# A change to a kernel

A Trainium2 kernel in raw Bass. Each change is traced through the code before it is run; then its result is given, and at the end why.

## The inputs

From the reference program:

~~~python
D_MODEL = 1024
BATCH = 1
SEQ = 256
DEPTH = 2
DEC_BATCH = 8
DEC_SEQ = 8
PAST_LEN = 2048
PAGE_SIZE = 128
D_MIX = D_MODEL
D_ATTN = D_MIX // 2
D_HG = D_MIX // 4
D_CONV = D_MIX - D_ATTN - D_HG
HEAD_DIM = 64
N_HEADS = D_ATTN // HEAD_DIM
N_KV_HEADS = 2
D_KV = N_KV_HEADS * HEAD_DIM
WINDOW = 128
ROPE_THETA = 10000.0
HG_DV = 64
HG_HEADS = D_HG // HG_DV
HG_DK = 64
D_FORGET = HG_HEADS * HG_DK
HG_CHUNK = 64
CONV_WIDTH = 3
D_IN = D_ATTN + 2 * D_KV + 2 * D_FORGET + 2 * D_HG + 3 * D_CONV
D_FF = 2816
FFN_RES_WEIGHT = 0.5
N_SUB = 3
RMS_EPS = 1e-6
NEG_BIG = -1e30
kernel_name = 'hymba_hgrn2_swa_conv_macaron_step'
F32 = jnp.float32
_drawn_inputs = setup_inputs
def setup_inputs(seed: int = 0) -> dict:
    key = jax.random.key(seed)
    ks = jax.random.split(key, 24)
    def nrm(k, shape, s):
        return jax.random.normal(k, shape, F32) * s
    win_buf = min(WINDOW, PAST_LEN)
    return {
        'x_prompt': nrm(ks[0], (BATCH, SEQ, D_MODEL), 1.0),
        'x_sample': nrm(ks[1], (DEC_BATCH, DEC_SEQ, D_MODEL), 1.0),
        'cache_k_win': nrm(ks[2], (DEPTH, DEC_BATCH, win_buf, N_KV_HEADS, HEAD_DIM), 1.0),
        'cache_v_win': nrm(ks[3], (DEPTH, DEC_BATCH, win_buf, N_KV_HEADS, HEAD_DIM), 1.0),
        'state_hgrn': nrm(ks[4], (DEPTH, DEC_BATCH, HG_HEADS, HG_DK, HG_DV), 0.5),
        'state_conv': nrm(ks[5], (DEPTH, DEC_BATCH, CONV_WIDTH - 1, D_CONV), 1.0),
        'c_prompt': nrm(ks[6], (BATCH, D_MODEL), 1.0),
        'c_sample': nrm(ks[7], (DEC_BATCH, D_MODEL), 1.0),
        'ada_w': nrm(ks[8], (DEPTH, D_MODEL, N_SUB * 3 * D_MODEL), 0.5 * D_MODEL ** -0.5),
        'ada_b': nrm(ks[9], (DEPTH, N_SUB * 3 * D_MODEL), 0.01),
        'norm_pre': 1.0 + nrm(ks[10], (DEPTH, N_SUB, D_MODEL), 0.05),
        'norm_post': 1.0 + nrm(ks[11], (DEPTH, N_SUB, D_MODEL), 0.05),
        'ffn_w_in': nrm(ks[12], (DEPTH, 2, D_MODEL, 2 * D_FF), D_MODEL ** -0.5),
        'ffn_w_out': nrm(ks[13], (DEPTH, 2, D_FF, D_MODEL), D_FF ** -0.5),
        'mix_w_in': nrm(ks[14], (DEPTH, D_MODEL, D_IN), D_MODEL ** -0.5),
        'mix_w_out': nrm(ks[15], (DEPTH, D_MIX, D_MODEL), D_MIX ** -0.5),
        'attn_sinks': nrm(ks[16], (DEPTH, N_HEADS), 0.5),
        'hgrn_lower_bounds': nrm(ks[17], (DEPTH, D_FORGET), 0.5),
        'hgrn_gnorm': 1.0 + nrm(ks[18], (DEPTH, HG_DV), 0.05),
        'conv_w': nrm(ks[19], (DEPTH, CONV_WIDTH, D_CONV), CONV_WIDTH ** -0.5),
    }
def setup_inputs(seed=0):
    import zlib
    import numpy as np
    out = dict(_drawn_inputs(seed))
    spreads = {}
    factors = {}
    for name, (base, spread) in spreads.items():
        noise = np.random.default_rng([zlib.crc32(name.encode()), seed]).standard_normal(out[name].shape)
        drawn = base * np.exp(spread * noise) if base else spread * noise
        out[name] = __import__('jax').numpy.asarray(drawn.astype(out[name].dtype))
    for name, factor in factors.items():
        out[name] = (out[name] * factor).astype(out[name].dtype)
    return out
~~~

## The kernel

This version passes the check below. Parts that the changes do not touch are left out, as marked.

~~~python
from contextlib import ExitStack
import numpy as np
import concourse.bass as bass
from concourse import mybir
F32 = mybir.dt.float32
F32R = mybir.dt.float32r
ACT = mybir.ActivationFunctionType
ALU = mybir.AluOpType
AX = mybir.AxisListType
P = 128
D = 1024
KT = D // P
DEPTH = 2
TP, NB, TS = 256, 8, 8
T = TP + NB * TS
NS = 1 + NB
DFF = 2816
FT = DFF // P
NH, NKV, HD, WIN = 8, 2, 64, 128
NG = NH // NKV
# ... lines 21 to 26 left out
IT_IN, IT_OUT, IT_MI, IT_MO = 11, 4, 5, 2
W_IN, W_OUT = KT * 256, (FT // 2) * 256
OFF_F0I = 0
OFF_F0O = OFF_F0I + IT_IN
OFF_MI = OFF_F0O + IT_OUT
OFF_MO = OFF_MI + IT_MI
OFF_F1I = OFF_MO + IT_MO
OFF_F1O = OFF_F1I + IT_IN
ITS = OFF_F1O + IT_OUT
# ... lines 36 to 42 left out
AT_GAP, AT_OUT, AT_FFN = {0: 16, 2: 40, 3: 56}, 24, {2: 32, 3: 48}
# ... lines 44 to 51 left out
Z_F, Z_Q, Z_I, Z_K, Z_V, Z_A, Z_CC, Z_CH, Z_G, Z_B = 0, 2, 4, 6, 7, 8, 12, 14, 16, 18
# ... lines 53 to 55 left out
NL = len(LEVELS)
NLS = 4
CH = 64
USED = [l * ITS + o for l in range(DEPTH) for o in (OFF_F0O + IT_OUT - 1, OFF_MO + IT_MO - 1, OFF_F1O + IT_OUT - 1)]
C_ID, C_ROT, C_ONE, C_BD, C_SEL = 0, 128, 256, 384, 512
# ... lines 61 to 67 left out
NC_ = C_RS + T
R_AB, R_PRE, R_POST, R_SINK, R_SINKS, R_GN, R_CW = 0, 72, 96, 120, 128, 130, 131
NR = 137
ACT_CHAIN = 7
POOL_CHAIN = 10
# ... lines 73 to 114 left out
def trunk(nc, A, O):
    ctx = ExitStack()
    with ctx:
        def sb(name, shape, dt=F32):
            return ctx.enter_context(nc.sbuf_tensor(name, shape, dt))
        def sem(name):
            return ctx.enter_context(nc.semaphore(name))
# ... lines 122 to 128 left out
        split = sb("split", [P, 4, W_OUT])
        ada = sb("ada", [P, 2, 1024])
        cst = sb("cst", [P, NC_])
# ... lines 132 to 145 left out
        dec = sb("dec", [P, 2, 12])
        mx = sb("mx1", [P, 20])
        den = sb("den", [P, 20])
        with ExitStack() as ffn_scope:
            hmh = ffn_scope.enter_context(nc.sbuf_tensor("hmh", [P, KT, T], F32R))
            hml = ffn_scope.enter_context(nc.sbuf_tensor("hml", [P, KT, T], F32R))
# ... lines 152 to 158 left out
        s0 = sb("s0", [P, 2, NB, 64])
        big = sb("big", [P, 4920])
        PS = ctx.enter_context(nc.psum_tensor("PS", [P, 8, 512], F32))
# ... lines 162 to 166 left out
        kk, bb, eb = yf[:, 0:640], yf[:, 640:1280], yf[:, 1280:1920]
# ... lines 168 to 174 left out
        ktok = kt_.rearrange("p (a b) -> p a b", a=3)
        LV = big[:, 0:3840].rearrange("p (l a t) -> p l (a t)", l=6, a=2)
        DS = tail[:, :, 0:512].rearrange("p s (c a v) -> p s c a v", c=2, a=2)
        vm = big[0:64, 1032:3080].rearrange("p (h b v) -> p h b v", h=4, b=NB)
        SC0 = big[:, 0:8 * 129].rearrange("p (h k) -> p h k", h=8)
        wt = [split[:, 2 * n:2 * n + 2, W_IN:W_OUT] for n in (0, 1)]
        SC1 = [w[:, :, 0:514].rearrange("p s (t k) -> p s t k", t=2) for w in wt]
        SS = [w[:, :, 514:707] for w in wt]
        va = big[:, 3860:4244].rearrange("p (a b) -> p a b", a=3)
        up = big[:, 4244:4920].rearrange("p (a t) -> p a t", a=2)
        PT = yf[:, 0:2048].rearrange("p (s t) -> p s t", s=4)
        qs = tail[:, 1, 512:768].rearrange("p (b r) -> p b r", b=NB)
        PT0 = sf[:, 0:1024].rearrange("p (s t) -> p s t", s=2)
        PC = yf[:, 2048:2560]
        PN = sf[0:64, 1536:2048]
        ident = cst[:, C_ID:C_ID + P]
        rotm = cst[:, C_ROT:C_ROT + P]
        ones = cst[:, C_ONE:C_ONE + P]
        bd = cst[:, C_BD:C_BD + P]
# ... lines 194 to 251 left out
        s_out = sem("s_out")
        s_st = sem("s_st")
        s_rt0 = sem("s_rt0")
        s_ach = sem("s_ach")
        s_dch = sem("s_dch")
        s_pch = sem("s_pch")
        s_held = sem("s_held")
        s_pch2 = sem("s_pch2")
# ... lines 260 to 266 stand in the diff
        MIN_ = A["m_in"].rearrange("l u p n -> (l u) p n")
        MOUT = A["m_out"].rearrange("l u p n -> (l u) p n")
        ADA = A["ada_w"]
        class Chain:
            def __init__(self, eng, s, per_layer):
                self.eng, self.s, self.per, self.base, self.n = eng, s, per_layer, 0, 0
            def mark(self, ins):
                self.n += 1
# ... lines 275 to 278 left out
            def link(self, ins):
                self.wait(self.mark(ins))
        def by_seq(t, k0, n):
            return t[:, k0:k0 + n, 1:NS].unsqueeze(3).to_broadcast([P, n, NB, TS])
        def seq(t):
            return t[:, :, TP:T].rearrange("p k (b t) -> p k b t", t=TS)
        def hold(eng):
            eng.sem_inc(s_held, 1)
        block = ctx.enter_context(nc.Block())
        @block.sync
        def _(sp):
            sp.dma_start(cT[:, :, 0:NS], A["c"]).then_inc(s_load, 16)
            sp.dma_start(cst[:, 0:C_COS], A["cst"][:, 0:C_COS]).then_inc(s_load, 16)
# ... lines 292 to 294 left out
            def piece(p):
                if HOMES[p] in taken:
                    sp.wait_ge(s_part, taken[HOMES[p]] + 2)
                taken[HOMES[p]] = p
                for half in (0, 1):
                    sp.dma_start(home(p)[half], ADA[p, :, 1024 * half:1024 * (half + 1)]).then_inc(s_ada[p % LANDS], 16)
            def weights(g, slot, src, width):
                sp.wait_ge(s_hi[slot], g + 1)
                sp.wait_ge(s_lo[slot], g + 1)
                sp.dma_start(raw[:, slot, 0:width], src).then_inc(s_raw[slot], 16)
# ... lines 305 to 309 left out
            def ffn_in(l, f, off):
                def both(it):
                    for slot in (0, 1):
                        weights(l * ITS + off + it, slot, WIN_[(l * 2 + f) * 2 * IT_IN + it * 2 + slot], W_IN)
                n = 3 * l + 2 * f
                if n == 0:
                    both(1)
                    sp.wait_ge(s_p0, 7)
                    piece(0)
                    sp.wait_ge(s_p0, 8)
                    for p in (1, 3, 5, 2):
                        piece(p)
                    for it in range(2, IT_IN):
                        both(it)
# ... lines 324 to 330 stand in the diff
                            piece(p)
                    if n == 3:
                        free_ffn((l - 1) * ITS + OFF_F1O + IT_OUT - 1, AT_GAP[2])
                    ahead = 8 if n in AT_FFN else 0
                    for it in range(1, ahead + 1):
                        piece(AT_FFN[n] + it - 1)
                        both(it)
                    hold(sp)
                    with sp.Fori(ahead + 1, IT_IN) as it:
                        both(it)
# ... lines 341 to 347 left out
            def ffn_out(l, f, off, p0):
                for it in range(IT_OUT):
                    for slot in (0, 1):
                        weights(l * ITS + off + it, slot, WOUT[(l * 2 + f) * 2 * IT_OUT + it * 2 + slot], W_OUT)
                    if it == 1 and p0 is not None:
                        sp.wait_ge(s_used[1], l * ITS + off + 1)
                        for p in range(p0, p0 + 3):
                            piece(p)
            for l in range(DEPTH):
                ffn_in(l, 0, OFF_F0I)
                ffn_out(l, 0, OFF_F0O, AT_GAP[3 * l])
                for it in range(IT_MI):
                    for slot in (0, 1):
                        weights(l * ITS + OFF_MI + it, slot, MIN_[l * 2 * IT_MI + it * 2 + slot], W_IN)
                    if it == 0:
                        free_ffn(l * ITS + OFF_F0O + IT_OUT - 1, AT_GAP[3 * l])
                        sp.wait_ge(s_part, AT_GAP[3 * l] + 9)
                        sp.dma_start(kc[:, :, 0:WIN], A["k"][l]).then_inc(s_cache, 16)
                        sp.dma_start(vc[:], A["v"][l]).then_inc(s_cache, 16)
                        sp.dma_start(s0[:], A["s"][l]).then_inc(s_cache, 16)
                def out_weights(it):
                    for slot in (0, 1):
                        weights(l * ITS + OFF_MO + it, slot, MOUT[l * 2 * IT_MO + it * 2 + slot], W_IN)
# ... lines 371 to 380 stand in the diff
                sp.wait_ge(ev["dss"], l + 1)
                for e in (0, 1):
                    sp.dma_start(O["sp"][l, e],
                                  DS[64 * e:64 * e + 64, 1, 1, :, 64 * e:64 * e + 64]).then_inc(s_st, 16)
                sp.wait_ge(ev["s0n"], l + 1)
                sp.dma_start(O["ss"][l], s0[:]).then_inc(s_out, 16)
                sp.wait_ge(ev["qk"], l + 1)
                sp.dma_start(O["kp"][l], z[:, Z_K, P:TP]).then_inc(s_out, 16)
                sp.dma_start(O["ks"][l], kc[:, :, TS:WIN + TS]).then_inc(s_out, 16)
                sp.dma_start(O["vp"][l], va[:, 1, :]).then_inc(s_out, 16)
                sp.dma_start(O["vs"][l, 0:WIN - TS], vc[TS:WIN, :, :]).then_inc(s_out, 16)
                sp.dma_start(O["vn"][l], va[0:64, 2, :]).then_inc(s_out, 16)
# ... lines 393 to 401 left out
        def _(pe):
            mm = nc.tensor.matmul
# ... lines 404 to 447 left out
            def y_stats(n, bank):
# ... lines 449 to 451 left out
                mm(PS[:, bank, 0:T], ones, sq[:, 1, :], start=False, stop=True).then_inc(s_pst, 1)
            def ffn_in(l, f, off):
                n = 3 * l + 2 * f
                def body(it, done=None, pieces=(), norm=None):
                    g = l * ITS + off + it
                    split_ready(0, g)
                    pe.wait_ge(s_gread, (2 * l + f) * IT_IN + it + 1)
# ... lines 459 to 464 left out
                    pe.wait_ge(s_uread, (2 * l + f) * IT_IN + it + 1)
# ... lines 466 to 483 left out
            def ffn_out(l, f, off):
                pe.wait_ge(s_hl, (2 * l + f) * IT_IN + (FT // 2 + 1) // 2 + 1)
                hold(pe)
                for it in range(IT_OUT):
                    g = l * ITS + off + it
                    bank = 2 * (it % 2)
                    if it == 0:
                        pe.wait_ge(s_gread, (2 * l + f + 1) * IT_IN + 1)
                    if it == 1:
                        pe.wait_ge(s_uread, (2 * l + f + 1) * IT_IN + 1)
# ... lines 494 to 533 left out
            def mixer(l):
# ... lines 535 to 537 left out
                def grams(n):
                    a, cp = groups[n]
                    bank = 2 - 2 * (n % 2)
# ... lines 541 to 543 left out
                    for i, lv in enumerate(LEVELS[:NL if cp < 2 else NLS]):
                        for c in members(cp):
                            for e in (0, 1):
                                rows = slice(64 * e, 64 * e + 64)
                                col = a * T + c * CH
# ... lines 549 to 558 left out
                def levels(n):
# ... lines 560 to 562 left out
                    top = NL if cp < 2 else NLS
                    for i in range(top):
                        for c in members(cp):
                            bank, col = place(a, c)
                            rows = slice(64 * (c % 2), 64 * (c % 2) + 64)
# ... lines 568 to 573 left out
                def unit(u):
                    if u:
                        pe.wait_ge(ev["un"], 6 * l + u)
                    hold(pe)
                    if u < 2:
                        rows = slice(64 * u, 64 * u + 64)
                        for b in range(NB):
                            q = qs[rows, b, :]
                            p0, c0 = 32 * (b % 4), 192 * (b // 4)
                            mm(PS[p0:p0 + 32, 6, c0:c0 + WIN], q, kc[rows, b, 0:WIN], start=True, stop=True)
                            last = mm(PS[p0:p0 + 32, 6, c0 + WIN:c0 + 192], q, kc[rows, :, WIN:WIN + TS],
                                      start=True, stop=True)
                    else:
                        n, s = (u - 2) // 2, (u - 2) % 2
                        rows = slice(64 * n, 64 * n + 64)
                        for t in (0, 1):
                            last = mm(PS[:, 6, t * 256:(t + 1) * 256], z[rows, Z_A + 2 * s + t, P:TP],
                                      z[rows, Z_K, 0:TP], start=True, stop=True)
                    last.then_inc(ev["us"], 1)
                pe.wait_ge(ev["kh"], l + 1)
                pe.wait_ge(ev["sn"], 3 * l + 3)
# ... lines 595 to 602 left out
                pe.wait_ge(ev["rp"], 3 * l + 3)
# ... lines 604 to 607 left out
                for n in range(6):
# ... lines 609 to 611 left out
                    if n == 4:
                        for c2 in (0, 1):
                            for b in (0, 1):
                                for c in (0, 1):
                                    rows = slice(64 * c, 64 * c + 64)
                                    last = mm(PS[:, 2 + c, c2 * 256 + b * P:c2 * 256 + (b + 1) * P],
                                              ktok[rows, c2, b * P:(b + 1) * P], vtok[rows, c2, b * P:(b + 1) * P],
                                              start=True, stop=True)
                        last.then_inc(ev["ds"], 1)
                    if n < 5:
                        unit(n + 1)
                for t in range(NG):
                    for n in (0, 1):
                        rows = slice(64 * n, 64 * n + 64)
# ... lines 626 to 631 stand in the diff
                for c in (1, 2, 3):
                    d = c - 1
                    for a in (0, 1):
                        bank, at = place(a, c)
                        last = mm(PS[:, bank, at:at + CH], DS[:, d // 2, d % 2, a, :],
# ... lines 637 to 719 stand in the diff
            def started(slot, k):
                if k == 0:
                    split_ready(slot, 0)
                pe.wait_ge(s_hml, k + 1)
                for t in (0, 1):
                    last = mm3(PS[:, 2 * slot + t, 0:T], slot, k * 256 + t * P, hmh[:, k, :], hml[:, k, :],
                               k == 0, k == KT - 1)
                if k == KT - 1:
# ... lines 728 to 754 left out
            for l in range(DEPTH):
# ... lines 756 to 759 left out
                for it in range(IT_MI):
# ... lines 761 to 773 left out
                    if it == 4:
                        pe.wait_ge(ev["sn"], 3 * l + 2)
# ... lines 776 to 782 left out
                    if it == 3:
                        pe.wait_ge(ev["sn"], 3 * l + 1)
                        rotated((Z_A + 1, Z_A + 2))
                mixer(l)
                for it in range(IT_MO):
                    g = l * ITS + OFF_MO + it
                    split_ready(0, g)
                    if it == 0:
                        pe.wait_ge(ev["mixl"], 4 * (l + 1))
# ... lines 792 to 807 left out
        def _(act):
            a_ = nc.scalar.activation
            ch = Chain(act, s_ach, ACT_CHAIN)
            def hi_split(slot, g, width):
                act.wait_ge(s_raw[slot], 16 * (g + 1))
                act.wait_ge(s_used[slot], g + 1)
                a_(WHI[:, slot, 0:width], raw[:, slot, 0:width], ACT.Copy).then_inc(s_hi[slot], 1)
            def ada_copy(c):
                act.wait_ge(s_part, PIECES * (c + 1) + 1)
                act.wait_ge(s_adt, c + 1)
                a_(adp[:], PS[:, 6 + c % 2, :], ACT.Copy).then_inc(s_adp, 1)
# ... lines 819 to 833 left out
            def feed(done, m, a, b):
# ... lines 835 to 839 left out
                a_(hmh[:, a:b, TP:T], sq[:, a:b, TP:T], ACT.Copy).then_inc(s_hmh, 1)
# ... lines 841 to 850 left out
            def squares(k, bank, pair_, m):
                n = pair_ // 4
                act.wait_ge(s_acc, pair_ + 1)
                if pair_ % 4 == 0:
                    act.wait_ge(ev["gs"], n + 2)
                if pair_ % 4 < 3:
                    a_(sq[:, 0:2, :], PS[:, bank:bank + 2, 0:T], ACT.Square).then_inc(s_sqd, 1)
                    gated(k, bank, m)
                else:
                    act.wait_ge(s_half, n + 1)
                    a_(sq[:, 0, :], PS[:, bank, 0:T], ACT.Square).then_inc(s_sqd, 1)
                    gated(k, bank, m)
                    act.wait_ge(s_used[1], USED[n] + 2)
                    a_(sq[:, 1, :], PS[:, bank + 1, 0:T], ACT.Square).then_inc(s_last, 1)
                gated(k + 1, bank + 1, m)
                return a_(y[:, k:k + 2, TP:T], PS[:, bank:bank + 2, TP:T], ACT.Copy)
            def ffn_in(l, f, off, turns):
                silu_set()
                def body(it, width):
# ... lines 870 to 879 left out
                    a_(hh[:, it * 2:it * 2 + 2, :], hf, ACT.Copy).then_inc(s_hh, 1)
# ... lines 881 to 894 left out
            def forget(l, it):
# ... lines 896 to 899 left out
                if it == 2:
                    act.wait_ge(ev["itp"], l + 1)
                    a_(vtok[:, 0:2, :], PS[:, 4, 0:512], ACT.Copy)
                    a_(vtok[0:64, 2, :], PS[0:64, 5, 0:256], ACT.Copy).then_inc(ev["it"], 1)
                    act.wait_ge(ev["d0"], 2 * l + 1)
                    a_(LV[:, 0:3, :], LV[:, 0:3, :], ACT.Exp).then_inc(ev["e0"], 1)
                    a_(eb, bb, ACT.Exp).then_inc(ev["eb"], 1)
# ... lines 907 to 911 left out
                if it == 4:
                    act.wait_ge(ev["vtp"], l + 1)
                    a_(va[:, 0:2, :], PS[:, 5, 0:256], ACT.Copy)
                    a_(va[0:64, 2, :], PS[0:64, 5, 256:384], ACT.Copy).then_inc(ev["vt"], 1)
            def mixer(l):
                def exps(tiles, at):
                    for i, t in enumerate(tiles):
                        last = a_(t, t, ACT.Exp, bias=mx[:, at + i:at + i + 1], accum_out=den[:, at + i:at + i + 1])
                    return last
                act.wait_ge(ev["ktp"], l + 1)
                a_(ktok[:, 0:2, :], PS[:, 4, 0:512], ACT.Copy)
# ... lines 923 to 964 stand in the diff
            silu_set()
            a_(cT[:, :, 0:NS], cT[:, :, 0:NS], ACT.Silu).then_inc(s_c, 1)
            act.wait_ge(ev["lbd"], 1)
            exp_set()
            a_(lbt[:, 0:DEPTH, :], lbt[:, 0:DEPTH, :], ACT.Exp).then_inc(ev["lbe"], 1)
            act.wait_ge(s_xin, 16)
            for k in range(KT):
                a_(sq[:, k, :], x[:, k, :], ACT.Square).then_inc(s_sqx, 1)
            hi_split(0, 0, W_IN)
# ... lines 974 to 977 left out
            def first_copy(k):
# ... lines 979 to 981 left out
                a_(adps[k % 2], PS[:, 6 + k % 2, 0:256], ACT.Copy).then_inc(s_a0, 1)
# ... lines 983 to 1044 left out
        def _(dve):
            v = nc.vector
            tt, ts, stt = v.tensor_tensor, v.tensor_scalar, v.scalar_tensor_tensor
            ch = Chain(dve, s_dch, 0)
            def lo_split(slot, g, width):
                dve.wait_ge(s_hi[slot], g + 2)
                tt(WLO[:, slot, 0:width], raw[:, slot, 0:width], WHI[:, slot, 0:width].bitcast(F32),
                   ALU.subtract).then_inc(s_lo[slot], 1)
            def mod_out(pair_):
                dve.wait_ge(s_adt, pair_ + 2)
                src = PS[:, 6 + pair_ % 2, :].rearrange("p (i g s) -> p g i s", i=4, g=4)
                for h in (0, 1):
# ... lines 1057 to 1060 left out
                    tt(out, src[:, 2 * h:2 * h + 2, :, 0:NS], b, ALU.add).then_inc(s_mod, 1)
# ... lines 1062 to 1071 left out
            def normed(a, b):
                tt(sq[:, a:b, :], x[:, a:b, :], rst[:].unsqueeze(1).to_broadcast([P, b - a, T]),
                   ALU.mult).then_inc(s_mt, 1)
            def samples(a, b):
                return sq[:, a:b, TP:T].rearrange("p k (b t) -> p k b t", t=TS)
            def shifted(done, m, a, b):
                dve.wait_ge(s_mt, done + 1)
                ch.link(tt(samples(a, b), samples(a, b), by_seq(mod[m], 16 + a, b - a), ALU.mult))
                tt(samples(a, b), samples(a, b), by_seq(mod[m], 8 + a, b - a), ALU.add).then_inc(s_ms, 1)
# ... lines 1081 to 1159 left out
            def ffn_out(l, f, off, m, sub, n):
# ... lines 1161 to 1165 left out
                if f == 0 or l < DEPTH - 1:
                    scale_ready(m, par).then_inc(ev["gs"], 1)
                else:
                    dve.sem_inc(ev["gs"], 1)
                dve.wait_ge(ev["gs"], n + 2)
# ... lines 1171 to 1182 left out
            def forget(l, it):
# ... lines 1184 to 1203 left out
                if it in (1, 2):
# ... lines 1205 to 1212 left out
                    stt(w, w, -1.0, w, ALU.mult, ALU.min).then_inc(ev["d0"], 1)
# ... lines 1214 to 1223 left out
                if it == 3:
                    dve.wait_ge(ev["eb"], l + 1)
                    e3 = eb.rearrange("p (a t) -> p a t", a=2)
                    v.tensor_copy(dec[:, :, 0:4], e3[:, :, CH - 1:TP:CH])
                    v.tensor_copy(dec[:, :, 4:12], e3[:, :, TP + TS - 1:T:TS]).then_inc(ev["dec"], 1)
            def sines(l, r):
                w = 2 if r < 2 else 1
                dve.wait_ge(ev["rot"], 3 * l + r + 1)
                if r == 2:
                    dve.wait_ge(ev["rp"], 3 * l + 1)
                tt(tail[:, r % 2, 0:w * T].rearrange("p (n t) -> p n t", n=w), PS[:, 4:4 + w, 0:T],
                   sinT.unsqueeze(1).to_broadcast([P, w, T]), ALU.mult).then_inc(ev["sn"], 1)
            def mixer(l):
                def masked(n):
                    rows, w = (slice(0, P), NL) if n % 3 < 2 else (slice(0, 64), NLS)
# ... lines 1239 to 1241 left out
                    for e in (0, 1):
                        tt(am[n % 2][rows, e, 0:w * CH], PS[rows, 2 - 2 * (n % 2) + e, 0:w * CH], gram[rows, 0:w * CH],
                           ALU.mult).then_inc(ev["am"], 1)
                def unit(u):
                    dve.wait_ge(ev["us"], 6 * l + u + 1)
                    if u < 2:
                        stt(SS[u][:, :, 0:192], PS[:, 6, 0:384].rearrange("p (g k) -> p g k", g=2), SCALE,
                            msks, ALU.mult, ALU.add).then_inc(ev["un"], 1)
                    else:
                        n, s = (u - 2) // 2, (u - 2) % 2
                        stt(SC1[n][:, s, :, 0:256], PS[:, 6, :].rearrange("p (t k) -> p t k", t=2), SCALE,
                            mskp.unsqueeze(1).to_broadcast([P, 2, 256]), ALU.mult, ALU.add).then_inc(ev["un"], 1)
                def top(n):
                    dve.wait_ge(ev["un"], 6 * l + 2 * n + 4)
                    v.tensor_reduce(mx[:, 8 + 4 * n:12 + 4 * n].rearrange("p (s t) -> p s t", s=2), SC1[n], AX.X,
                                    ALU.max, negate=True).then_inc(ev["ex"], 1)
# ... lines 1258 to 1263 left out
                dve.wait_ge(ev["rp"], 3 * l + 3)
# ... lines 1265 to 1268 left out
                unit(1)
                dve.wait_ge(ev["un"], 6 * l + 2)
                for n in (0, 1):
                    last = v.tensor_reduce(mx[:, 16 + 2 * n:18 + 2 * n], SS[n], AX.X, ALU.max, negate=True)
                last.then_inc(ev["sex"], 1)
                masked(3)
                unit(2)
                masked(4)
                unit(3)
                masked(5)
# ... lines 1279 to 1295 stand in the diff
                        last = stt(d[:, a, :], b[:, a, :], dec[:, a, c:c + 1], d[:, a, :], ALU.mult, ALU.add)
# ... lines 1297 to 1304 stand in the diff
                    stt(SC0[:, 4 * n:4 * n + 4, 0:P], PS[:, n, :].rearrange("p (h k) -> p h k", h=4), SCALE,
                        mskp[:, 128:256].unsqueeze(1).to_broadcast([P, 4, P]), ALU.mult, ALU.add)\
                        .then_inc(ev["scd"], 1)
                dve.wait_ge(ev["scd"], 2 * (l + 1))
                v.tensor_reduce(mx[:, 0:8], SC0, AX.X, ALU.max, negate=True).then_inc(ev["ex"], 1)
# ... lines 1310 to 1324 stand in the diff
                    last = tt(s0[:, a], s0[:, a], PS[:, 2 + a, :].rearrange("p (b v) -> p b v", v=64), ALU.add)
                last.then_inc(ev["s0n"], 1)
                dve.wait_ge(ev["exd"], 4 * l + 4)
                ch.link(v.reciprocal(den[:, 0:8], den[:, 0:8]))
                tt(SC0[:, :, 0:P], SC0[:, :, 0:P], den[:, 0:8].unsqueeze(2).to_broadcast([P, 8, P]),
                   ALU.mult).then_inc(ev["exn"], 1)
                zo, zr = z[:, Z_Q:Z_Q + 2, :], z[:, Z_I:Z_I + 2, :]
                dve.wait_ge(ev["orr"], l + 1)
                ch.link(stt(zo, zo, par[:, R_GN:R_GN + 1], zr, ALU.mult, ALU.mult))
                tt(zo, zo, z[:, Z_G:Z_G + 2, :], ALU.mult).then_inc(ev["og"], 1)
# ... lines 1335 to 1351 stand in the diff
            for d in range(1, DEPTH):
                ch2.link(tt(lbt[:, 2, :], lbt[:, 2, :], lb2[:, d, :], ALU.max))
            tt(lbt[:, 0:DEPTH, :], lb2[:], lbt[:, 2:3, :].to_broadcast([P, DEPTH, 2]), ALU.subtract)\
                .then_inc(ev["lbd"], 1)
            dve.wait_ge(ev["lbe"], 1)
            ch2.link(v.tensor_copy(lbt[:, 2, :], lbt[:, 0, :]))
            for d in range(1, DEPTH):
                ch2.link(tt(lbt[:, 2, :], lbt[:, 2, :], lbt[:, d, :], ALU.add))
            ch2.link(v.reciprocal(lbt[:, 3, :], lbt[:, 2, :]))
            ch2.link(tt(lbt[:, 0:DEPTH, :], lbt[:, 0:DEPTH, :], lbt[:, 3:4, :].to_broadcast([P, DEPTH, 2]), ALU.mult))
            ch2.link(v.tensor_copy(lbt[:, 2, :], lbt[:, 0, :]))
# ... lines 1363 to 1366 left out
            dve.sem_inc(ev["gs"], 1)
            for l in range(DEPTH):
# ... lines 1369 to 1403 left out
                scale_ready(1, par).then_inc(ev["gs"], 1)
                dve.wait_ge(ev["gs"], 3 * l + 3)
# ... lines 1406 to 1423 left out
        def _(pool):
            g_ = nc.gpsimd
            tt = g_.tensor_tensor
            ch = Chain(pool, s_pch, POOL_CHAIN)
# ... lines 1428 to 1430 left out
            g_.memset(cT[:, :, NS:32], 0.0).then_inc(ev["kvo"], 1)
            pool.wait_ge(s_xin, 16)
            pool.sem_inc(s_x, KT)
            def gates(n, m, pairs):
                for i in pairs:
                    pool.wait_ge(s_sqp, 4 * n + i + 2)
                    ys = y[:, 2 * i:2 * i + 2, TP:T].rearrange("p k (b t) -> p k b t", t=TS)
                    tt(ys, ys, by_seq(mod[m], 2 * i, 2), ALU.mult).then_inc(s_ys, 1)
            def conv(l):
                zc, zh, zb = (z[:, a:a + 2, :] for a in (Z_CC, Z_CH, Z_B))
                def rows(t, start, width):
# ... lines 1442 to 1463 left out
                tt(zc, zc, zb, ALU.mult).then_inc(ev["cv"], 1)
            pool.wait_ge(s_ada[0], 32)
            pool.dma_start(cst[:, C_COS:NC_], A["cst"][:, C_COS:NC_]).then_inc(s_late, 16)
            pool.dma_start(cpv[:], A["cprev"]).then_inc(s_late, 16)
            for l in range(DEPTH):
# ... lines 1469 to 1478 left out
                for r, (t0, t1, step) in enumerate(((Z_K, Z_A + 1, 2), (Z_A + 1, Z_A + 3, 1), (Z_A + 3, Z_A + 4, 1))):
# ... lines 1480 to 1483 left out
                    pool.wait_ge(ev["sn"], 3 * l + r + 1)
                    tt(zr, zr, tail[:, r % 2, 0:w * T].rearrange("p (n t) -> p n t", n=w),
                       ALU.add).then_inc(ev["rp"], 1)
                    if r == 0:
                        pool.wait_ge(ev["ends"], l + 1)
                        tt(zf1, zf1, kk, ALU.mult).then_inc(ev["kh"], 1)
                pool.wait_ge(ev["rp"], 3 * l + 3)
                g_.tensor_copy(kc[:, :, WIN:WIN + TS], z[:, Z_K, TP:T].rearrange("p (b t) -> p b t", t=TS))
                g_.tensor_copy(qs.rearrange("p b (a t) -> p a b t", t=TS),
                               z[:, Z_A:Z_A + 4, TP:T].rearrange("p k (b t) -> p k b t", t=TS)).then_inc(ev["qk"], 1)
                pool.wait_ge(ev["dec"], l + 1)
                tt(eb, eb, z[:, Z_Q:Z_Q + 2, :].rearrange("p a t -> p (a t)"), ALU.mult).then_inc(ev["ebq"], 1)
                conv(l)
                pool.wait_ge(ev["gr"], 6 * (l + 1))
                for h in range(4):
# ... lines 1499 to 1504 stand in the diff
                last.then_inc(ev["sd"], 1)
                gates(3 * l + 1, 1, range(4))
                gates(3 * l + 2, 2, range(4))
                assert ch.n == POOL_CHAIN, ch.n
def laid_out(i):
    c = np.ascontiguousarray
    def cols(a):
        a = a.reshape(*a.shape[:-1], a.shape[-1] // P, P)
        return np.moveaxis(a, (-1, -2), (0, 1))
    x = np.concatenate([i["x_prompt"][0], i["x_sample"].reshape(NB * TS, D)])
# ... lines 1515 to 1527 left out
    at = 0
# ... lines 1529 to 1536 left out
    rows = np.concatenate([heads, 512 + np.arange(512)])
# ... lines 1538 to 1590 left out
~~~

## The check

Each version is built for the chip and then run in the instruction-level simulator with its race detector on. The run must end, and the outputs must be finite and agree with the reference within bounds. A version can fail by a data race, a semaphore race, a deadlock, NaN or inf, wrong values, a read of memory that it has not written, or a refusal by the build. The simulator fills memory that was never written with NaN and refuses most reads of bytes that still belong to an earlier tile.

## Change 1, to the kernel above

~~~diff
--- before.py
+++ after.py
@@ -260,7 +260,7 @@
         ev = {}
         for n in ("e f g b d0 e0 z0 ends eb kh0 kh itp it ktp kt gr am ds dss obk oev osq ost orr og oh "
                   "lv us un vm dsm s0n rot qk vtp vt sc scd ex exn pt ptd pv pvd ss ssd sex sexn spt sptd spv spvd "
-                  "cv cst mixl kvo exd at lbd lbe gs sc0 ob sn rp ssd2 sd ebq dec").split():
+                  "cv cst mixl kvo exd at lbd lbe gs sc0 ob sn rp ssd2 sd ebq dec dsr rcs rch").split():
             ev[n] = sem("e_" + n)
         WIN_ = A["w_in"].rearrange("l f u p n -> (l f u) p n")
         WOUT = A["w_out"].rearrange("l f u p n -> (l f u) p n")
@@ -324,7 +324,8 @@
                         for p in {2: (7, 4, 9), 3: (6,), 4: (8,)}.get(it, (it + 5,)):
                             piece(p)
                 else:
-                    both(0)
+                    if n != 2:
+                        both(0)
                     if n == 2:
                         sp.wait_ge(s_used[1], l * ITS + OFF_MO + IT_MO + 1)
                         for p in range(AT_OUT + 5, AT_OUT + len(OUT_GAP)):
@@ -371,10 +372,15 @@
                 out_weights(0)
                 sp.wait_ge(ev["sc0"], l + 1)
                 out_weights(1)
+                first_in = l * ITS + OFF_F1I
                 if l == 0:
                     sp.wait_ge(ev["mixl"], 4 * (l + 1))
-                    for p in range(AT_OUT, AT_OUT + 5):
+                    for p in range(AT_OUT, AT_OUT + 3):
                         piece(p)
+                    weights(first_in, 0, WIN_[(l * 2 + 1) * 2 * IT_IN], W_IN)
+                    for p in range(AT_OUT + 3, AT_OUT + 5):
+                        piece(p)
+                    weights(first_in, 1, WIN_[(l * 2 + 1) * 2 * IT_IN + 1], W_IN)
                 sp.wait_ge(ev["cv"], l + 1)
                 sp.wait_ge(ev["vt"], l + 1)
                 sp.wait_ge(s_cache, 48 * (l + 1))
@@ -626,6 +632,24 @@
                         last = mm(PS[:, n, t * P:(t + 1) * P], z[rows, Z_A + t, 0:P], z[rows, Z_K, 0:P],
                                   start=True, stop=True)
                 last.then_inc(ev["sc0"], 1)
+                pe.wait_ge(ev["vm"], l + 1)
+                pe.wait_ge(ev["dsr"], l + 1)
+                hold(pe)
+                for a in (0, 1):
+                    for e in (0, 1):
+                        h = 2 * a + e
+                        last = mm(PS[64 * e:64 * e + 64, 2 + a, :], ktok[0:64, 2, 64 * h:64 * h + 64],
+                                  vm[:, h].rearrange("p b v -> p (b v)"), start=True, stop=True)
+                last.then_inc(ev["dsm"], 1)
+                pe.wait_ge(ev["sexn"], 2 * (l + 1))
+                pe.wait_ge(ev["un"], 6 * (l + 1))
+                hold(pe)
+                for n in (0, 1):
+                    for g in (0, 1):
+                        c0 = (2 * n + g) * P
+                        nc.tensor.transpose(PS[:, 7, c0:c0 + P], SS[n][:, g, 0:WIN], ident)
+                        last = nc.tensor.transpose(PS[0:64, 6, c0:c0 + P], SS[n][:, g, WIN:192], ident)
+                last.then_inc(ev["pt"], 1)
                 pe.wait_ge(ev["ebq"], l + 1)
                 pe.wait_ge(ev["dss"], l + 1)
                 hold(pe)
@@ -637,83 +661,70 @@
                                   eb[:, a * T + c * CH:a * T + (c + 1) * CH], start=False, stop=True,
                                   skip_group_check=True)
                 last.then_inc(ev["ob"], 1)
-                pe.wait_ge(ev["un"], 6 * (l + 1))
                 hold(pe)
                 for a in (0, 1):
                     for b in range(NB):
                         for e in (0, 1):
                             rows = slice(64 * e, 64 * e + 64)
                             col = a * T + TP + TS * b
-                            last = mm(PS[rows, 6, a * 64 + TS * b:a * 64 + TS * (b + 1)], s0[rows, a, b, :],
-                                      eb[rows, col:col + TS], start=True, stop=True)
+                            at = 256 + a * 64 + TS * b
+                            last = mm(PS[rows, 5, at:at + TS], s0[rows, a, b, :],
+                                      eb[rows, col:col + TS], start=True, stop=True, skip_group_check=True)
                 last.then_inc(ev["obk"], 1)
-                pe.wait_ge(ev["sexn"], 2 * (l + 1))
-                pe.wait_ge(ev["oev"], 2 * (l + 1))
-                pe.wait_ge(ev["scd"], 2 * l + 1)
-                for n in (0, 1):
-                    for g in (0, 1):
-                        c0 = (2 * n + g) * P
-                        nc.tensor.transpose(PS[:, 6, c0:c0 + P], SS[n][:, g, 0:WIN], ident)
-                        last = nc.tensor.transpose(PS[0:64, 0, c0:c0 + P], SS[n][:, g, WIN:192], ident)
-                last.then_inc(ev["pt"], 1)
-                pe.wait_ge(ev["osq"], l + 1)
-                for a in (0, 1):
-                    last = mm(PS[:, 4 + a, 0:T], bd, z[:, Z_I + a, :], start=True, stop=True)
-                last.then_inc(ev["ost"], 1)
-                pe.wait_ge(ev["vm"], l + 1)
-                hold(pe)
-                for a in (0, 1):
-                    for e in (0, 1):
-                        h = 2 * a + e
-                        last = mm(PS[64 * e:64 * e + 64, 2 + a, :], ktok[0:64, 2, 64 * h:64 * h + 64],
-                                  vm[:, h].rearrange("p b v -> p (b v)"), start=True, stop=True)
-                last.then_inc(ev["dsm"], 1)
-                pe.wait_ge(ev["ptd"], 4 * l + 1)
-                hold(pe)
-                for n in (0, 1):
+                def blocks(n, bank):
+                    pe.wait_ge(ev["ssd"], 2 * l + n + 1)
+                    hold(pe)
+                    for kb in (0, 1):
+                        for t in range(NG):
+                            last = nc.tensor.transpose(PS[:, bank + kb, t * P:(t + 1) * P],
+                                                       SC1[n][:, t // 2, t % 2, kb * P:(kb + 1) * P], ident)
+                    last.then_inc(ev["pt"], 1)
+                def cached(n):
                     rows = slice(64 * n, 64 * n + 64)
                     mm(PS[rows, 6, 0:256], va[0:64, 2, rows], PN[:, 256 * n:256 * (n + 1)], start=True, stop=True)
                     for b in range(NB):
                         c0 = (b // 4) * P + 32 * (b % 4)
                         last = mm(PS[rows, 6, c0:c0 + 32], vc[:, b, rows], PC[:, 256 * n + c0:256 * n + c0 + 32],
                                   start=False, stop=True, skip_group_check=True)
-                last.then_inc(ev["pv"], 1)
+                    return last
+                pe.wait_ge(ev["scd"], 2 * (l + 1))
+                blocks(0, 0)
+                pe.wait_ge(ev["ptd"], 4 * l + 1)
+                hold(pe)
+                cached(0)
+                pe.wait_ge(ev["osq"], l + 1)
+                for a in (0, 1):
+                    last = mm(PS[:, 4 + a, 0:T], bd, z[:, Z_I + a, :], start=True, stop=True)
+                last.then_inc(ev["ost"], 1)
+                cached(1).then_inc(ev["pv"], 1)
+                pe.wait_ge(ev["s0n"], l + 1)
+                blocks(1, 2)
                 pe.wait_ge(ev["exn"], l + 1)
-                pe.wait_ge(ev["scd"], 2 * (l + 1))
+                pe.wait_ge(ev["orr"], l + 1)
                 for n in (0, 1):
                     for t in range(NG):
-                        last = nc.tensor.transpose(PS[:, n, t * P:(t + 1) * P], SC0[:, NG * n + t, 0:P], ident)
+                        last = nc.tensor.transpose(PS[:, 4 + n, t * P:(t + 1) * P], SC0[:, NG * n + t, 0:P], ident)
                 last.then_inc(ev["pt"], 1)
-                pe.wait_ge(ev["ssd"], 2 * (l + 1))
-                pe.wait_ge(ev["s0n"], l + 1)
-                pe.wait_ge(ev["orr"], l + 1)
-                for s in range(4):
-                    kb, n = s // 2, s % 2
-                    for t in range(NG):
-                        last = nc.tensor.transpose(PS[:, 2 + s, t * P:(t + 1) * P],
-                                                   SC1[n][:, t // 2, t % 2, kb * P:(kb + 1) * P], ident)
-                    if n:
-                        last.then_inc(ev["pt"], 1)
+                pe.wait_ge(ev["ptd"], 4 * l + 3)
+                pe.wait_ge(ev["mixl"], 4 * l + 2)
+                hold(pe)
+                for n in (0, 1):
+                    for kb in (0, 1):
+                        last = mm(PS[64 * n:64 * n + 64, 6, :], va[:, kb, 64 * n:64 * n + 64], PT[:, 2 * n + kb, :],
+                                  start=(kb == 0), stop=(kb == 1))
+                last.then_inc(ev["pv"], 1)
+                pe.wait_ge(ev["ptd"], 4 * l + 4)
+                hold(pe)
+                for n in (0, 1):
+                    last = mm(PS[64 * n:64 * n + 64, 7, :], va[:, 0, 64 * n:64 * n + 64], PT0[:, n, :],
+                              start=True, stop=True)
+                last.then_inc(ev["pv"], 1)
                 split_ready(0, l * ITS + OFF_MO)
-                pe.wait_ge(ev["ptd"], 4 * l + 2)
-                pe.wait_ge(ev["mixl"], 4 * l + 2)
+                pe.wait_ge(ev["mixl"], 4 * l + 3)
                 hold(pe)
                 for t in (0, 1):
                     for k in range(4, KT):
                         mm3(PS[:, t, 0:T], 0, k * 256 + t * P, hmh[:, k, :], hml[:, k, :], k == 4, False)
-                pe.wait_ge(ev["mixl"], 4 * l + 3)
-                hold(pe)
-                for n in (0, 1):
-                    last = mm(PS[64 * n:64 * n + 64, 6, :], va[:, 0, 64 * n:64 * n + 64], PT0[:, n, :],
-                              start=True, stop=True)
-                last.then_inc(ev["pv"], 1)
-                pe.wait_ge(ev["ptd"], 4 * l + 4)
-                hold(pe)
-                for n in (0, 1):
-                    for kb in (0, 1):
-                        last = mm(PS[64 * n:64 * n + 64, 2, :], va[:, kb, 64 * n:64 * n + 64], PT[:, 2 * kb + n, :],
-                                  start=(kb == 0), stop=(kb == 1))
-                last.then_inc(ev["pv"], 1)
             pe.wait_ge(s_c, 1)
             pe.wait_ge(s_load, 16 * 4)
             x_stats(0)
@@ -923,42 +934,43 @@
                 a_(ktok[0:64, 2, :], PS[0:64, 5, 0:256], ACT.Copy).then_inc(ev["kt"], 1)
                 act.wait_ge(ev["sex"], l + 1)
                 exps([SS[n][:, g, :] for n in (0, 1) for g in (0, 1)], 16).then_inc(ev["exd"], 1)
+                act.wait_ge(ev["cv"], l + 1)
+                a_(hmh[:, 6:8, :], z[:, Z_CC:Z_CC + 2, :], ACT.Copy).then_inc(ev["cst"], 1)
                 for n in (0, 1):
                     act.wait_ge(ev["ex"], 3 * l + n + 1)
                     exps([SC1[n][:, t // 2, t % 2, :] for t in range(4)], 8 + 4 * n).then_inc(ev["exd"], 1)
-                act.wait_ge(ev["ex"], 3 * l + 3)
-                exps([SC0[:, h, :] for h in range(4)], 0)
+                act.wait_ge(ev["pt"], 4 * l + 1)
+                a_(PC, PS[:, 7, :], ACT.Copy)
+                a_(PN, PS[0:64, 6, :], ACT.Copy).then_inc(ev["ptd"], 1)
                 act.wait_ge(ev["ob"], l + 1)
                 o4 = z[:, Z_Q:Z_Q + 2, :].rearrange("p a (c t) -> p a c t", t=CH)
                 a_(o4[:, :, 0:5:2, :], PS[:, 4, 0:6 * CH].rearrange("p (a c t) -> p a c t", a=2, c=3), ACT.Copy)
                 a_(o4[:, :, 1:4:2, :], PS[:, 5, 0:4 * CH].rearrange("p (a c t) -> p a c t", a=2, c=2),
                    ACT.Copy).then_inc(ev["oev"], 1)
+                act.wait_ge(ev["ex"], 3 * l + 3)
+                exps([SC0[:, h, :] for h in range(4)], 0)
                 act.wait_ge(ev["oev"], 2 * (l + 1))
                 a_(z[:, Z_I:Z_I + 2, :], z[:, Z_Q:Z_Q + 2, :], ACT.Square).then_inc(ev["osq"], 1)
                 exps([SC0[:, h, :] for h in range(4, 8)], 4).then_inc(ev["exd"], 1)
-                act.wait_ge(ev["pt"], 4 * l + 1)
-                a_(PC, PS[:, 6, :], ACT.Copy)
-                a_(PN, PS[0:64, 0, :], ACT.Copy).then_inc(ev["ptd"], 1)
                 act.wait_ge(ev["ost"], l + 1)
                 ch.link(a_(z[:, Z_I:Z_I + 2, :], PS[:, 4:6, 0:T], ACT.Ln, bias=EPS, scale=1.0 / HD))
                 a_(z[:, Z_I:Z_I + 2, :], z[:, Z_I:Z_I + 2, :], ACT.Exp, scale=-0.5).then_inc(ev["orr"], 1)
-                act.wait_ge(ev["cv"], l + 1)
-                a_(hmh[:, 6:8, :], z[:, Z_CC:Z_CC + 2, :], ACT.Copy).then_inc(ev["cst"], 1)
+                act.wait_ge(ev["pt"], 4 * l + 2)
+                a_(PT[:, 0:2, :], PS[:, 0:2, :], ACT.Copy).then_inc(ev["ptd"], 1)
                 act.wait_ge(ev["pv"], 3 * l + 1)
                 for a in range(4):
                     last = a_(hmh[:, a, TP:T].rearrange("p (b t) -> p b t", t=TS),
                               PS[:, 6, 0:256].rearrange("p (b a t) -> p a b t", a=4, t=TS)[:, a], ACT.Copy)
                 last.then_inc(ev["pvd"], 1)
-                act.wait_ge(ev["pt"], 4 * l + 2)
-                a_(PT0, PS[:, 0:2, :], ACT.Copy).then_inc(ev["ptd"], 1)
+                act.wait_ge(ev["pt"], 4 * l + 3)
+                a_(PT[:, 2:4, :], PS[:, 2:4, :], ACT.Copy).then_inc(ev["ptd"], 1)
+                act.wait_ge(ev["pt"], 4 * l + 4)
+                a_(PT0, PS[:, 4:6, :], ACT.Copy).then_inc(ev["ptd"], 1)
                 act.wait_ge(ev["og"], l + 1)
                 a_(hmh[:, 4:6, :], z[:, Z_Q:Z_Q + 2, :], ACT.Copy).then_inc(ev["oh"], 1)
-                for i in (0, 1):
-                    act.wait_ge(ev["pt"], 4 * l + i + 3)
-                    a_(PT[:, 2 * i:2 * i + 2, :], PS[:, 2 * i + 2:2 * i + 4, :], ACT.Copy).then_inc(ev["ptd"], 1)
-                for blk in (0, 1):
-                    act.wait_ge(ev["pv"], 3 * l + blk + 2)
-                    a_(hmh[:, 0:4, blk * P:(blk + 1) * P], PS[:, (6, 2)[blk], :].rearrange("p (a t) -> p a t", a=4),
+                for blk, bank in ((1, 6), (0, 7)):
+                    act.wait_ge(ev["pv"], 3 * l + 3 - blk)
+                    a_(hmh[:, 0:4, blk * P:(blk + 1) * P], PS[:, bank, :].rearrange("p (a t) -> p a t", a=4),
                        ACT.Copy).then_inc(ev["pvd"], 1)
             act.wait_ge(s_load, 16 * 4)
             act.wait_ge(ev["kvo"], 1)
@@ -1279,17 +1291,18 @@
                 top(0)
                 unit(4)
                 dve.wait_ge(ev["exd"], 4 * l + 1)
-                ch.link(v.reciprocal(den[:, 16:20], den[:, 16:20]))
-                for n in (0, 1):
-                    tt(SS[n][:, :, 0:192], SS[n][:, :, 0:192],
-                       den[:, 16 + 2 * n:18 + 2 * n].unsqueeze(2).to_broadcast([P, 2, 192]),
-                       ALU.mult).then_inc(ev["sexn"], 1)
+                v.reciprocal(den[:, 16:20], den[:, 16:20]).then_inc(ev["rcs"], 1)
                 dve.wait_ge(ev["ds"], l + 1)
                 dve.wait_ge(ev["lv"], 6 * l + 5)
                 for c in (0, 1):
                     last = tt(DS[:, :, c], PS[:, 2 + c, :].rearrange("p (c a v) -> p c a v", c=2, a=2),
                               bd.unsqueeze(1).unsqueeze(1).to_broadcast([P, 2, 2, P]), ALU.mult)
-                ch.link(last)
+                last.then_inc(ev["dsr"], 1)
+                unit(5)
+                dve.wait_ge(ev["exd"], 4 * l + 2)
+                v.reciprocal(den[:, 8:12], den[:, 8:12]).then_inc(ev["rch"], 1)
+                top(1)
+                dve.wait_ge(ev["dsr"], l + 1)
                 for c in range(1, 4):
                     d, b = DS[:, c // 2, c % 2], DS[:, (c - 1) // 2, (c - 1) % 2]
                     for a in (0, 1):
@@ -1297,8 +1310,6 @@
                     if c < 3:
                         ch.link(last)
                 last.then_inc(ev["dss"], 1)
-                unit(5)
-                top(1)
                 dve.wait_ge(ev["sc0"], l + 1)
                 v.tensor_copy(SC0[:, :, 128:129], sink.unsqueeze(2))
                 for n in (0, 1):
@@ -1310,15 +1321,14 @@
                 dve.wait_ge(ev["obk"], l + 1)
                 dve.wait_ge(ev["oev"], 2 * l + 1)
                 o = z[:, Z_Q:Z_Q + 2, TP:T]
-                tt(o, o, PS[:, 6, 0:128].rearrange("p (a t) -> p a t", a=2), ALU.add).then_inc(ev["oev"], 1)
-                for n in (0, 1):
-                    dve.wait_ge(ev["exd"], 4 * l + n + 2)
-                    d = den[:, 8 + 4 * n:12 + 4 * n]
-                    ch.link(v.reciprocal(d, d))
-                    tt(SC1[n][:, :, :, 0:256], SC1[n][:, :, :, 0:256],
-                       d.rearrange("p (s t) -> p s t", s=2).unsqueeze(3).to_broadcast([P, 2, 2, 256]),
-                       ALU.mult).then_inc(ev["ssd"], 1)
-                lo_split(1, l * ITS + OFF_MO, W_IN)
+                tt(o, o, PS[:, 5, 256:384].rearrange("p (a t) -> p a t", a=2), ALU.add).then_inc(ev["oev"], 1)
+                dve.wait_ge(ev["exd"], 4 * l + 3)
+                d = den[:, 12:16]
+                ch.link(v.reciprocal(d, d))
+                dve.wait_ge(ev["ssd"], 2 * l + 1)
+                tt(SC1[1][:, :, :, 0:256], SC1[1][:, :, :, 0:256],
+                   d.rearrange("p (s t) -> p s t", s=2).unsqueeze(3).to_broadcast([P, 2, 2, 256]),
+                   ALU.mult).then_inc(ev["ssd"], 1)
                 dve.wait_ge(ev["dsm"], l + 1)
                 dve.wait_ge(ev["sd"], l + 1)
                 for a in (0, 1):
@@ -1335,17 +1345,18 @@
                 dve.wait_ge(ev["cst"], l + 1)
                 tt(hml[:, 6:8, :], z[:, Z_CC:Z_CC + 2, :], hmh[:, 6:8, :].bitcast(F32),
                    ALU.subtract).then_inc(ev["mixl"], 1)
+                dve.wait_ge(ev["pvd"], 3 * l + 1)
+                tt(seq(hml[:, 0:4, :]), PS[:, 6, 0:256].rearrange("p (b a t) -> p a b t", a=4, t=TS),
+                   seq(hmh[:, 0:4, :].bitcast(F32)), ALU.subtract).then_inc(ev["mixl"], 1)
                 dve.wait_ge(ev["oh"], l + 1)
                 dve.wait_ge(ev["og"], l + 1)
                 tt(hml[:, 4:6, :], zo, hmh[:, 4:6, :].bitcast(F32), ALU.subtract).then_inc(ev["mixl"], 1)
-                dve.wait_ge(ev["pvd"], 3 * l + 1)
-                tt(seq(hml[:, 0:4, :]), PS[:, 6, 0:256].rearrange("p (b a t) -> p a b t", a=4, t=TS),
-                   seq(hmh[:, 0:4, :].bitcast(F32)), ALU.subtract).then_inc(ev["mixl"], 1)
-                for blk in (0, 1):
-                    dve.wait_ge(ev["pvd"], 3 * l + blk + 2)
-                    last = tt(hml[:, 0:4, blk * P:(blk + 1) * P], PS[:, (6, 2)[blk], :].rearrange("p (a t) -> p a t", a=4),
+                for blk, bank in ((1, 6), (0, 7)):
+                    dve.wait_ge(ev["pvd"], 3 * l + 3 - blk)
+                    last = tt(hml[:, 0:4, blk * P:(blk + 1) * P], PS[:, bank, :].rearrange("p (a t) -> p a t", a=4),
                               hmh[:, 0:4, blk * P:(blk + 1) * P].bitcast(F32), ALU.subtract)
                 last.then_inc(ev["mixl"], 1)
+                lo_split(1, l * ITS + OFF_MO, W_IN)
             dve.wait_ge(s_load, 16 * 4)
             ch2 = Chain(dve, s_pch2, 0)
             ch2.link(v.tensor_copy(lbt[:, 2, :], lb2[:, 0, :]))
@@ -1499,6 +1510,15 @@
                     last = tt(vm[:, h], vtok[0:64, 2, 64 * h:64 * h + 64].unsqueeze(1).to_broadcast([64, NB, 64]),
                               seqm[0:64, :].unsqueeze(2).to_broadcast([64, NB, 64]), ALU.mult)
                 last.then_inc(ev["vm"], 1)
+                pool.wait_ge(ev["rcs"], l + 1)
+                for n in (0, 1):
+                    tt(SS[n][:, :, 0:192], SS[n][:, :, 0:192],
+                       den[:, 16 + 2 * n:18 + 2 * n].unsqueeze(2).to_broadcast([P, 2, 192]),
+                       ALU.mult).then_inc(ev["sexn"], 1)
+                pool.wait_ge(ev["rch"], l + 1)
+                tt(SC1[0][:, :, :, 0:256], SC1[0][:, :, :, 0:256],
+                   den[:, 8:12].rearrange("p (s t) -> p s t", s=2).unsqueeze(3).to_broadcast([P, 2, 2, 256]),
+                   ALU.mult).then_inc(ev["ssd"], 1)
                 pool.wait_ge(ev["obk"], l + 1)
                 for a in (0, 1):
                     last = tt(s0[:, a], s0[:, a], dec[:, a, 4:12].unsqueeze(2).to_broadcast([P, NB, 64]), ALU.mult)
~~~

### Trace

1. The hunks, in order.
 - `ev` gains dsr, rcs and rch.
 - SP skips `both(0)` at n = 2. After three ada pieces it issues slot 0 of that iteration, then two pieces, then slot 1.
 - PE moves dsm (banks 2, 3) and the SS transposes (banks 7 and 6) ahead of ob. obk goes from bank 6 to bank 5, columns 256:384.
 - PE regroups blocks, cached, ost, the SC0 transposes (banks 4, 5) and pv (banks 6, 7).
 - ACT reorders cst, PC/PN, oev, PT and PT0.
 - DVE splits the reciprocals, moves unit(5)/top(1), reorders mixl and moves `lo_split(1, ...)` to the end.
 - Pool takes the SS and SC1[0] multiplications.

2. Is the skipped SP load replaced exactly once? n = 3l+2f is 2 only for l=0, f=1, and the early loads sit under `if l == 0`. Indices (0*2+1)*22 = 22 and 23 match `(l * 2 + f) * 2 * IT_IN + slot`. For l=1, n is 5 and `both(0)` stays. Counts on s_raw agree. Whether the MO phase needs piece AT_OUT+3 before the last MO split depends on PE lines left out; nothing printed shows a cycle.

3. Does the late `lo_split(1, MO)` block SP in a cycle? `out_weights(1)` waits s_lo[1] for that split. SP's later DMAs are outputs plus first_in loads. The printed DVE mixer lines wait for compute events and not for those DMAs. The split is delayed, with no cycle on these lines.

4. Counters at l=0. pt: SS 1, blocks(0) 2, blocks(1) 3, SC0 4. ACT waits 1, 2, 3, 4 and gives ptd 1 to 4 for PC/PN, PT[0:2], PT[2:4], PT0. PE's pv2 waits ptd 3 and pv3 waits ptd 4. pv 2 is bank 6 (blk 1) and pv 3 is bank 7 (blk 0); `3 * l + 3 - blk` gives 2 and 3. mixl: hml 6:8 is 1, samples 2, hml 4:6 3, prompt 4. PE needs 2 before rewriting bank 6 and 3 before k = 4..7. The layer-1 counts add 4, 3 and 4 the same way.

5. Can ACT and DVE block each other? DVE unit(5), then exd 2, needs ACT's SC1[0] exps, which need cv and top(0)'s ex 1. Pool's conv precedes its gr wait. DVE then runs top(1), ex 2, and ACT gives exd 3. ACT waits pt 1, which needs vm, dsr, un and sexn; Pool gives sexn after rcs, which needs exd 1. ACT next needs ob, which needs dss and ebq. DVE scd gives ex 3, obk is PE's own work, and oev 1 is ACT's. DVE then finds exd 3 and Pool's ssd 1. exn needs exd 4, orr needs ost, ost needs osq, and osq needs oev 2. The chain runs through.

6. Is ssd a semaphore with two incrementers in disorder? Pool increments to 2l+1, and DVE has `dve.wait_ge(ev["ssd"], 2 * l + 1)` before its own increment. Pool's next one is a layer later. That wait orders them.

7. Aliases in yf: eb is 1280:1920, and PT slots 2 and 3 cover 1024:2048. PT[2:4] is written after pt 3, and PE issues those transposes after ob and obk have read eb; matmuls complete in program order by the Trainium skill's TensorE page. PT[0:2] ends at 1024 and PC starts at 2048, so neither touches eb. Slot order `2 * n + kb` matches blocks(n).

8. Pool operands: SS, SC1[0] and den are all SBUF, so the no-PSUM rule is kept. den[16:20] is complete at rcs and den[8:12] at rch. Pool's multiplications follow ACT's exps through those waits.

9. Moved PSUM writes. dsm overwrites banks 2 and 3 after dsr, which follows the DVE reads of ds. SS transposes overwrite bank 6 after un 6. blocks(0, 0) waits scd 2, so both score reads of banks 0 and 1 are over. blocks(1, 2) waits s0n, which is the reader of dsm. SC0 transposes in banks 4 and 5 wait orr, after the Ln read. cached waits ptd 1. Earlier users of bank 7 lie partly in lines left out.

10. obk's new home. The last ob matmul increments ob. ACT waits `act.wait_ge(ev["ob"], l + 1)` and then reads `PS[:, 4, 0:6 * CH]` and `PS[:, 5, 0:4 * CH]`, i.e. bank 5, columns 0:256, all 128 partitions. PE after ob only does `hold(pe)`, which is `eng.sem_inc(s_held, 1)` and waits for nothing. Then it runs 2*8*2 = 32 matmuls into `PS[rows, 5, at:at + TS]`. First trip: a=0, b=0, at=256. Middle: a=1, b=0, at=320. Last: a=1, b=7, at=376, ending at 384.

11. Are the bytes disjoint? Yes: 0:256 against 256:384. The values are safe too: `start=True` clears bits and not data, and ob's accumulation is finished by then. DVE's read of 256:384 waits obk and oev 1.

12. Is the bank itself ordered? The ACT read requires only ob, which precedes obk. PE has no wait on oev between ob and obk. Neither side waits for the other, so a PE write and a ScalarE read can hit bank 5 in every quadrant at once. The Trainium skill's PSUM page states that such a pair raises PSUM_COLLISION even at disjoint columns, and that the reader gets wrong data. Before the change obk lay in bank 6, apart from the bank 4 and 5 reads, so the move opened this.

13. Could something incidental order it? ACT reaches the ob wait after the PC/PN copies; if it is there early, ob releases it while PE starts on the 32 matmuls. `pe.wait_ge(ev["osq"], l + 1)` comes only after obk, before ost. No printed line closes the pair.

14. Weighing: counts, aliases and the wait graph close on the printed lines. What remains is bank 5, with PE writing obk while ACT copies oev, unordered in both layers. Because the columns are disjoint, only a check working by bank reports it, which leaves some chance of a pass. The forecast is a data race in the form of a PSUM bank conflict.

Verdict before the run: it fails with a data race (chance of passing: 36 in 100).

### Result

The version failed with a data race.

~~~text
PsumBankConflict: PSUM bank conflict (core 0): Activation READ(PS) and the earlier PE WRITE(PS) both use PSUM bank 5, partitions 0-31, and nothing orders them: the earlier instruction is PE instruction #2631 and engine Activation is only synchronized with PE instructions through #2620.
Prior Instruction I-3664 :  PE Matmult out=[dt.float32@PS_set+2856:[[4096, 64], [1, 8]]] in=[dt.float32@y_set+1576:[[2560, 64], [1, 8]], dt.float32@s0_set+320:[[1024, 64], [1, 64]]] start_tensor_calc=True stop_tensor_calc=True tile_size=(64, 64) tile_position=(0, 0) 
Current Instruction I-10072 : ACT Activation out=[dt.float32@z_set+704:[[6400, 128], [320, 2], [128, 2], [1, 64]]] in=[dt.float32@PS_set+2560:[[4096, 128], [1, 256]], 0, 1, 0] func=ActivationFunctionType.Copy  update:S[e_oev]++1
~~~

## Trying a fix

Step 12 found this fault. PE #2631, a write at PS_set+2856 (bank 5, column 296: obk a=0, b=5), meets ACT's read at +2560 for `oev`; ACT is synchronized only through PE #2620. PE must wait for `oev` 2l+1 before the obk matmuls, which keeps their new bank.

~~~diff
--- before.py
+++ after.py
@@ -662,4 +662,5 @@
                                   skip_group_check=True)
                 last.then_inc(ev["ob"], 1)
+                pe.wait_ge(ev["oev"], 2 * l + 1)
                 hold(pe)
                 for a in (0, 1):
~~~

ACT's first `oev` increment follows both copies, so the wait puts obk behind the bank 5 read. ACT needs only pt 1, ob and exps fed before obk, so no cycle appears. DVE's second increment follows obk and hence the PE wait. The remaining risk is a fault hidden until now: PC and PN are written earlier than before, and other users of yf, sf and bank 7 may stand in left-out lines. Chance of passing: 82 in 100.

The patched version passed the check.

The pass confirms that a wait for the first `oev` increment orders ACT's bank 5 read before obk, without a deadlock; the patched version was not run on a chip. The patch cures the fault and gives up obk's overlap with ACT's copies. On the printed lines, bank 7 after ptd 4l+1 looks free for obk too; that was not run, and other users of bank 7 may stand in left-out lines. The forecast's "needs only pt 1, ob and exps" is false: ACT also passes `act.wait_ge(ev["cv"], l + 1)` first. Pool's `conv(l)` comes before Pool's own wait for obk, so this adds no cycle.

## Why change 1 failed

The rule is per bank × quadrant, from the message and the Trainium skill's PSUM page. That page measures a TensorE write against a ScalarE read at disjoint columns as `PSUM_COLLISION`, mostly with wrong read data, so a chip would be harmed where the two overlap in time (not run). Before the change obk wrote bank 6, so ACT's copies out of banks 4 and 5 needed no order against it.

The trace in hindsight. Step 12 decided it, on the facts set down in steps 10 and 11, which hold. The result settles step 13's doubt: nothing incidental orders the pair. It also settles step 14's doubt: the checker works by bank. Step 9 left earlier users of bank 7 to lines left out, and step 2 left the MO split's ada pieces to such lines; the patched version keeps both arrangements and passes. Step 3's list of SP's later DMAs leaves out the five ada pieces issued at l = 0; the patched version issues them too and ends.

To carry over. When matmul output moves into unused columns of a PSUM bank, check every ScalarE and VectorE access of that bank and quadrant for an ordering wait, because disjoint columns do not separate them.
